# A change to a kernel

A Trainium2 kernel in raw Bass. Each change is traced through the code before it is run; then its result is given, and at the end why.

## The inputs

From the reference program:

~~~python
D_MODEL = 2048
BATCH = 1
SEQ = 256
DEPTH = 1
ATTN_WIDTH = D_MODEL // 2
ATTN_HEAD_DIM = 128
N_ATTN_HEADS = ATTN_WIDTH // ATTN_HEAD_DIM
SSM_WIDTH = D_MODEL - ATTN_WIDTH
SSM_HEAD_DIM = 64
N_SSM_HEADS = SSM_WIDTH // SSM_HEAD_DIM
N_SSM_GROUPS = 2
SSM_HEADS_PER_GROUP = N_SSM_HEADS // N_SSM_GROUPS
D_STATE = 128
SSM_CONV = 4
SSM_CHUNK = 256
SSM_CONV_CH = SSM_WIDTH + 2 * N_SSM_GROUPS * D_STATE
MOBA_BLOCK = 256
MOBA_TOPK = 3
MOBA_Q_CHUNK = 32
REL_BUCKETS = 32
REL_MAX_DIST = 128
FFN_DIM = 5632
FFN_CONV = 3
IN_COLS = 3 * ATTN_WIDTH + 2 * SSM_WIDTH + 2 * N_SSM_GROUPS * D_STATE + N_SSM_HEADS
EPS = 1e-6
GRID_W = 64
MEM_LEN = 256
NA_HEADS = 8
NA_HEAD_DIM = 128
NA_WIDTH = NA_HEADS * NA_HEAD_DIM
NA_ROWS_MAX = 8
NA_COLS = 16
MLA_HEADS = 8
MLA_Q_RANK = 512
MLA_KV_RANK = 256
MLA_NOPE_DIM = 128
MLA_ROPE_DIM = 64
MLA_V_DIM = 128
MLA_QK_DIM = MLA_NOPE_DIM + MLA_ROPE_DIM
MLA_WIDTH = MLA_HEADS * MLA_V_DIM
ROPE_THETA = 10000.0
Q_BLOCK = 128
X_HEADS = 4
def setup_inputs(seed=0):
    out = dict(first_inputs(seed))
    for name, value in second_inputs(seed + 1).items():
        if name != "x":
            out[name + "_2"] = value
    return out
def setup_inputs(seed=0):
    import zlib
    import numpy as np
    out = dict(_drawn_inputs(seed))
    spreads = {}
    factors = {'norm_mix_g': 2.761,
     'conv_ssm_b': 8.0,
     'd_skip': 4.111,
     'ssm_norm_g': 3.47,
     'norm_ffn_g': 3.278,
     'conv_ffn_b': 8.0,
     'ln_mix_2': 2.926,
     'q_norm_2': 8.0,
     'kv_norm_2': 4.916,
     'na_out_norm_2': 5.122,
     'mla_out_norm_2': 5.479,
     'ln_mem_2': 8.0,
     'mem_norm_2': 8.0,
     'ln_ffn_2': 5.037,
     'final_norm_2': 2.789}
    for name, (base, spread) in spreads.items():
        noise = np.random.default_rng([zlib.crc32(name.encode()), seed]).standard_normal(out[name].shape)
        drawn = base * np.exp(spread * noise) if base else spread * noise
        out[name] = __import__('jax').numpy.asarray(drawn.astype(out[name].dtype))
    for name, factor in factors.items():
        out[name] = (out[name] * factor).astype(out[name].dtype)
    return out
~~~

## The kernel

This version passes the check below. Parts that the changes do not touch are left out, as marked.

~~~python
from contextlib import ExitStack
import numpy as np
import concourse.bass as bass
from concourse import mybir
F32 = mybir.dt.float32
F32R = mybir.dt.float32r
I32 = mybir.dt.int32
ALU = mybir.AluOpType
ACT = mybir.ActivationFunctionType
AX_X = mybir.AxisListType.X
P = 128
D = 2048
S = 256
# ... lines 14 to 25 left out
REL = 512
GRID = 64
# ... lines 28 to 39 left out
G0, _g = {}, 0
for _name, _n in GROUPS:
    G0[_name] = _g
# ... lines 43 to 46 left out
ADA_AT, ADA_TURN, ADA_LAST, ADA_SEM = [], [], [], []
# ... lines 48 to 89 left out
NORM = {_n: _i + 1 for _i, _n in enumerate(["mem", "mix", "mixs", "moba", "ffn", "lnmix", "qkv", "na", "mla"])}
# ... lines 91 to 115 left out
def block_program(nc, stream, ada, xT, memT, vecs, consts, onehot, relb, rpb_dram, fin_row, out, rel_small,
                  rel_dram, k_dram, v_dram):
    ctx = ExitStack()
    with ctx:
        def sb(name, shape, dt=F32):
            return ctx.enter_context(nc.sbuf_tensor(name, shape, dt))
        def sem(name):
            return ctx.enter_context(nc.semaphore(name))
# ... lines 124 to 129 left out
        arena = sb("arena", [P, 15 * 1024])
        with nc.sbuf_tensor("work", [P, 4096], F32) as work, nc.sbuf_tensor("rstd", [P, 3 * S], F32) as rstd:
# ... lines 132 to 139 left out
        ones = sb("ones", [P, P])
        mod = sb("mod", [P, 6, 16])
        small = sb("small", [P, 64])
# ... lines 143 to 156 left out
        qx_r, kx_r = region(0, 16), region(2, 16)
# ... lines 158 to 168 left out
        ps = ctx.enter_context(nc.psum_tensor("ps", [P, 8, 512], F32))
        tab_row = stage_v[0:8, 0:REL]
        dt_row = stage_v[0:16, REL:REL + S]
        def xtok(t, lo, n):
            half, at = lo // 512, lo % 512
            return stage_v[:, lo:lo + n] if t == 0 else v_r[:, half, 512 + at:512 + at + n]
        scratch = arena[:, 14336:15360]
        row_a, row_b, row_c = rstd[:, 0:S], rstd[:, S:2 * S], rstd[:, 2 * S:3 * S]
# ... lines 177 to 180 left out
        EARLY4 = arena[:, 10240:11264]
        fin_ln = small[:, 48:64]
        fin_sq, fin_v, fin_u, fin_y = small[:, 48:56], small[:, 56:58], small[:, 58:60], small[:, 60:62]
# ... lines 184 to 187 left out
        def tok(i, t):
            return small[:, 40 + 4 * i + t:41 + 4 * i + t]
        tok_v, tok_u = small[:, 16:18], small[:, 18:20]
        TOKENS = {"na": small[:, 20:22], "mla": small[:, 22:24], "lnmem": small[:, 24:26], "lnffn": small[:, 40:42]}
# ... lines 192 to 195 left out
        def quad_turned_at(q):
            return ps[:, 4 + 2 * (q % 2):6 + 2 * (q % 2), :].rearrange("p b (c t) -> p (b c) t", t=S)
        def staging(k):
# ... lines 199 to 204 stand in the diff
            return sq[:, k % 2, 0:n * S].rearrange("p (c t) -> p c t", t=S)
        def tmp_of(k):
            return tmp[:, k % 2, :].rearrange("p (c t) -> p c t", t=S)
# ... lines 208 to 213 left out
        def early(k):
            return arena[:, 10240 + k * S:10240 + (k + 1) * S]
# ... lines 216 to 219 left out
        def stage(g):
            return arena[:, g * 1024:(g + 1) * 1024]
# ... lines 222 to 229 left out
        evac = [sem("evac0"), sem("evac1")]
# ... lines 231 to 234 left out
        fold_ready, dts_ready, zsq_ready = sem("fold_ready"), sem("dts_ready"), sem("zsq_ready")
# ... lines 236 to 242 left out
        reload_done, y_scaled = sem("reload_done"), sem("y_scaled")
# ... lines 244 to 260 left out
        r_ready, r_summed, row_ready = sem("r_ready"), sem("r_summed"), sem("row_ready")
        tok_ps, tok_ready = sem("tok_ps"), sem("tok_ready")
        last_res, last_sq = sem("last_res"), sem("last_sq")
        wa_pair, log_ready, root_ready = sem("wa_pair"), sem("log_ready"), sem("root_ready")
        fs_ready, fh_ready, fl_ready = sem("fs_ready"), sem("fh_ready"), sem("fl_ready")
        xr_ready, mod_scaled = sem("xr_ready"), sem("mod_scaled")
        taps_ready = sem("taps_ready")
# ... lines 268 to 273 stand in the diff
        def const(name, a=0, b=None):
            width = dict(CONST)[name]
# ... lines 276 to 284 left out
        def acc_tok(G):
            return ps[:, 2 * (G % 2):2 * (G % 2) + 2, :]
        def acc_b(c):
            return ps[:, 4 + 2 * c:6 + 2 * c, :].rearrange("p b (c t) -> p (b c) t", t=S)
        def ada_slot(n):
            at = ADA_AT[n] - 15360
            return arena[:, ADA_AT[n]:ADA_AT[n] + 1024] if at < 0 else work[:, 3072 + at:4096 + at]
# ... lines 292 to 305 left out
        def _(sp):
# ... lines 307 to 311 left out
            def ada_row(n):
# ... lines 313 to 320 left out
                if n == ADA_X:
                    sp.wait_ge(r_ready, NORM["mixs"])
# ... lines 323 to 391 left out
        def _(pool):
            pool.memset(ones[:, :], 1.0).then_inc(ones_ready, 1)
# ... lines 394 to 403 left out
        def _(act):
# ... lines 405 to 419 left out
            def group_done(halves):
                act.wait_ge(half_used, halves)
# ... lines 422 to 425 left out
            def square2(k, src, n=4):
                if k >= 2:
                    act.wait_ge(sq2_done, k - 1)
                act.activation(sq2(k, n), src, ACT.Square).then_inc(sq2_ready, 1)
            def res_quad(q):
                return res[:, 4 * q:4 * q + 4, :]
            def operand(name, q, at, free):
# ... lines 433 to 435 left out
                act.copy(a_hi[:, at:at + 4, :], tmp_of(k)).then_inc(ah_ready, 1)
            def load_bias(u, kind, h):
                slot = bias[:, u % 2, :]
                if kind == "moba":
                    for qt in range(2):
                        src = bass.AP(rel_dram.tensor, h * P * REL + S - 1 - P * qt, [[REL - 1, P], [1, seen(u, qt)]])
                        act.dma_start(slot[:, keys(u, qt)], src).then_inc(bias_landed[u % 2], 16)
                else:
                    act.dma_start(slot, rpb_dram[h]).then_inc(bias_landed[u % 2], 16)
            def exp_head(u):
                act.wait_ge(max_ready, u + 1)
                src = logit[:, u % 2, :] if u < 16 else ps[:, 4 + u % 2, :]
                for qt in range(2):
                    ins = act.activation(prob[:, u % 2, keys(u, qt)], src[:, keys(u, qt)],
                                         ACT.Exp, bias=small[:, 4 * (u % 2) + qt:4 * (u % 2) + qt + 1],
                                         scale=1.0 if u < 16 else 192 ** -0.5,
# ... lines 452 to 461 left out
            def head_operand(u, queries, at, gain, free):
# ... lines 463 to 466 left out
                act.activation(a_hi[:, at, :], o, ACT.Copy, scale=gain).then_inc(ah_ready, 1)
# ... lines 468 to 471 left out
            act.activation(small[:, 16:32], col("c", 0, 16), ACT.Silu).then_inc(c_ready, 1)
            memory = region(0, 16)
            def memory_pair(k):
                if k >= 4:
                    act.wait_ge(mem_low, k - 3)
                for j in range(2):
                    c = 2 * k + j
                    act.activation(mem_scaled(k)[:, j, :], memory[:, c, :], ACT.Copy, scale=col("mem_g", c))
                    ins = act.activation(a_hi[:, c, :], memory[:, c, :], ACT.Copy, scale=col("mem_g", c))
# ... lines 481 to 491 left out
            act.dma_start(con[:, :], consts).then_inc(s_const, 16)
            def spill_out(g):
# ... lines 494 to 499 stand in the diff
                t = tmp_of(k)
                for j in range(4):
                    c = 4 * q + j
                    ins = act.activation(t[:, j, :], t[:, j, :], ACT.Identity, bias=mod[:, 1, c:c + 1],
                                         scale=mod[:, 0, c:c + 1])
                ins.then_inc(tmp_ready, 1)
                operand("mix", q, 4 * q, 58 + 2 * q)
            for h in range(2, 64):
# ... lines 508 to 513 left out
                    act.wait_ge(rel_row, 1)
                    act.dma_start(rel_small, tab_row).then_inc(scr_stored, 16)
                if h in (29, 31, 33, 35):
# ... lines 517 to 533 stand in the diff
                    act.wait_ge(mod_scaled, 1)
                    mix_operand(0)
# ... lines 536 to 546 stand in the diff
            spill_out(7)
            for g in range(2):
                spill_out(g)
            hx, hb, hq = H0["xs"], H0["bz"], H0["qkv"]
            def rel_rows(j):
                dst = bass.AP(rel_dram.tensor, 2 * j * P * REL, [[REL, P], [P * REL, 2], [1, REL]])
                src = bass.AP(rel_small.tensor, 2 * j * REL, [[0, P], [REL, 2], [1, REL]])
                act.dma_start(dst, src).then_inc(scr_stored, 16)
            def first_taps(name, g, j, par):
                act.wait_ge(half_used, H0[name] + 8 * g + 8)
                for c in range(4):
                    act.activation(conv[:, par, c, :], acc(G0[name] + g)[:, c, :], ACT.Identity,
                                   scale=col("cs_w", 4 * (4 * j + c) + 3), bias=col("cs_b", 4 * j + c))\
# ... lines 560 to 563 left out
            def conv_silu(G, dst, par):
                act.wait_ge(evac[G % 2], G // 2 + 1)
                act.activation(dst, conv[:, par], ACT.Silu).then_inc(silu_ready, 1)
# ... lines 567 to 594 left out
            def qkv_out(g):
# ... lines 596 to 604 left out
                else:
                    j = g - 4
                    act.copy(v_r[:, :, 512 * j:512 * j + 512], acc_tok(G)).then_inc(evac[G % 2], 1)
# ... lines 608 to 661 left out
            act.wait_ge(r_summed, NORM["mixs"])
            rows2 = rstd[:, 0:2 * S]
            act.activation(rows2, ps[:, 6, :], ACT.Ln, scale=1.0 / 512, bias=small[:, 36:37]).then_inc(log_ready, 1)
            act.wait_ge(log_ready, 1)
            act.activation(rows2, rows2, ACT.Exp, scale=-0.5).then_inc(root_ready, 1)
# ... lines 667 to 702 left out
            act.wait_ge(r_summed, NORM["ffn"])
            act.activation(row_b, ps[:, 4, 0:S], ACT.Ln, scale=1.0 / D, bias=small[:, 36:37]).then_inc(log_ready, 1)
            act.wait_ge(log_ready, 2)
            act.activation(row_a, row_b, ACT.Exp, scale=-0.5).then_inc(root_ready, 1)
# ... lines 707 to 788 left out
            def res_turned(q):
                if q == 0:
                    act.wait_ge(tok_ready, 2)
# ... lines 792 to 833 left out
            def side(i):
# ... lines 835 to 842 left out
                if i in (14, 15):
                    j = i - 14
                    G = G0["ukv"] + 2 + j
                    group_done(H0["ukv"] + 3 + j)
                    if j == 0:
                        act.wait_ge(tok_ready, 3)
                    for t in range(2):
                        ins = act.activation(v2_r[:, t, 512 * j:512 * j + 512], acc_tok(G)[:, t, :], ACT.Copy,
                                             scale=tok(1, t))
# ... lines 852 to 871 left out
            hb2, hx = H0["wb2"], H0["xq"]
            his(hb2 + 5, 2)
# ... lines 874 to 881 stand in the diff
                residual_ready(from_)(q)
                for t in range(2):
# ... lines 884 to 912 left out
            def exp_x(u):
                act.wait_ge(max_ready, u + 1)
                for qt in range(2):
                    ins = act.activation(prob[:, u % 2, qt * S:(qt + 1) * S], ps[:, 4, qt * S:(qt + 1) * S],
                                         ACT.Exp, bias=small[:, 4 * (u % 2) + qt:4 * (u % 2) + qt + 1],
                                         scale=512 ** -0.5,
# ... lines 919 to 923 left out
            def xq_staged(x):
                if x == 0:
                    act.wait_ge(tok_ready, 4)
                stage_out(4 + x, G0["xq"] + x, hx + 8 * x + 8, lambda t: token("lnmem", t))
            def xo_high(q, src):
                act.wait_ge(half_used, hx + 26 + 2 * q)
                act.copy(a_hi[:, 4 * q:4 * q + 4, :], src).then_inc(ah_ready, 1)
# ... lines 931 to 972 left out
            def gate_silu(g, i=None):
                halves = hg + 8 * g + 8
                act.wait_ge(half_used, halves if i is None else i * 16 + halves)
                for t in range(2):
                    ins = act.activation(conv[:, g % 2, t, :], acc_tok(G0["gu"] + g)[:, t, 0:S], ACT.Silu,
                                         scale=tok(0, t))
                ins.then_inc(silu_ready, 1)
            his(hg + 12, 3)
            act.wait_ge(tok_ready, 5)
# ... lines 982 to 1001 left out
            def fin2_square(q, t):
                at = 2048 + q % 2 * 1024 + 512 * t
# ... lines 1004 to 1010 left out
            def fin2_scaled(t):
                act.wait_ge(fin_ready, t + 1)
                for q in range(2):
                    y = res_tok(q)[:, t, :]
                    act.activation(y, y, ACT.Copy, scale=fin_y[:, t:t + 1]).then_inc(out_scaled if q == 0 else out_own, 1)
# ... lines 1016 to 1028 left out
        def _(pe):
# ... lines 1030 to 1033 left out
            def half_T(h, out4, c0, first, last, chunks=4, i=None, step=0):
# ... lines 1035 to 1037 left out
                for k in range(2):
                    for f in range(chunks):
# ... lines 1040 to 1042 left out
                        pe.matmul(o, w_hi[:, h % SLOTS, w], a_lo[:, c0 + k, :], start=False, stop=False,
                                  skip_group_check=True)
# ... lines 1045 to 1130 left out
            def half_of(kind, name, n, per=8, c0=0, al=None):
                g, s = n // per, n % per
                G, h = G0[name] + g, H0[name] + n
                if s == 0:
                    pe.wait_ge(evac[G % 2], G // 2)
                if al is not None and s % 2 == 0:
                    al_quad(al + s // 2 + 1)
                if kind == "T":
                    half_T(h, acc(G), c0 + 2 * s, s == 0, s == per - 1)
                else:
                    half_N(h, acc_tok(G), c0 + 2 * s, s == 0, s == per - 1)
            def ada_sum(s, bank=7, at=0):
                pe.wait_ge(fold_ready, 2 * s + 2)
# ... lines 1144 to 1146 left out
                for r in range(4):
                    mm = pe.matmul(ps[32 * r:32 * r + 32, bank, at:at + 16], const("fold"), blocks[:, r, :],
                                   start=True, stop=True, skip_group_check=True)
                mm.then_inc(ada_summed, 1)
            def row_sums(name, *sums_):
                pe.wait_ge(r_ready, NORM[name])
                for o, parts in sums_:
                    for k, r in enumerate(parts):
                        mm = pe.matmul(o, ones[:, :], r, start=k == 0, stop=k == len(parts) - 1,
                                       skip_group_check=True)
                mm.then_inc(r_summed, 1)
            def token_sums(name, o, part_):
                pe.wait_ge(r_ready, NORM[name])
                for t in range(2):
                    mm = pe.matmul(o[:, t:t + 1], part_[:, t * P:(t + 1) * P], ones[:, 0:1], start=True, stop=True,
                                   skip_group_check=True)
                mm.then_inc(r_summed, 1)
            def transposed(src, o):
                for t in range(2):
# ... lines 1166 to 1172 stand in the diff
                    pe.matmul(ps[0:8, 1, 0:S], tab_rel, tab_hot[:, 0:S],
# ... lines 1174 to 1187 stand in the diff
                if n == 62:
                    ada_sum(1)
# ... lines 1190 to 1196 stand in the diff
            G, h = G0["dt"], H0["dt"]
            pe.wait_ge(evac[G % 2], G // 2)
            wait_half(h)
            wait_half(h + 1)
            o = acc_tok(G)[0:16, 0, 0:S]
            for k in range(16):
                w = slice(k * 16, (k + 1) * 16)
                pe.matmul(o, w_hi[:, h % 4, w], a_hi[:, k, :], start=k == 0, stop=False, skip_group_check=True)
                pe.matmul(o, w_hi[:, h % 4, w], a_lo[:, k, :], start=False, stop=False, skip_group_check=True)
                mm = pe.matmul(o, w_lo[:, h % SLOTS, w], a_hi[:, k, :], start=False, stop=k == 15,
                               skip_group_check=True)
            mm.then_inc(half_used, 2)
            def turn_steps():
                pe.wait_ge(dt_copied, 1)
                for t in range(2):
                    mm = pe.transpose(acc_tok(G0["dt"])[:, 1, 16 * t:16 * t + 16], dt_row[:, t * P:(t + 1) * P],
                                      ident[0:16, 0:16])
                mm.then_inc(dt_turned, 1)
            for n in range(24):
# ... lines 1216 to 1219 left out
                half_of("T", "bz", n)
# ... lines 1221 to 1231 left out
            pe.wait_ge(fold_ready, 7)
# ... lines 1233 to 1241 left out
            for g in range(2):
                pe.matmul(ps[:, 4 + g, 0:S], bc_r[:, g, 0:P], bc_r[:, 2 + g, :], start=True, stop=True,
                          skip_group_check=True)
                pe.matmul(ps[:, 4 + g, S:S + P], bc_r[:, g, P:S], bc_r[:, 2 + g, P:S], start=True,
                          stop=True, skip_group_check=True).then_inc(gram_ready, 1)
            def segment(h):
# ... lines 1248 to 1255 left out
                for k, r in enumerate((seg_hi, seg_lo)):
                    mm = pe.matmul(o[:, P:S], ones_r[:, :], r[:, h % 2, S:S + P], start=False, stop=k == 1,
                                   skip_group_check=True)
# ... lines 1259 to 1285 left out
            def scores(u):
# ... lines 1287 to 1289 left out
                if u == 1:
                    pe.wait_ge(fold_ready, ADA_X // 16)
# ... lines 1292 to 1295 left out
                for qt in range(2):
                    o = ps[:, 4 + u % 2, keys(u, qt)]
                    a = slice(qt * P, (qt + 1) * P)
                    if u < 16:
                        mm = pe.matmul(o, q_r[:, h, a], k_r[:, h, 0:seen(u, qt)], start=True, stop=True,
                                       skip_group_check=True)
                    else:
                        pe.matmul(o, qn_r[:, h, a], kn_r[:, h, :], start=True, stop=False, skip_group_check=True)
                        mm = pe.matmul(o, ckv_r[:, h // 2, a], ckv_r[:, 6 + h % 2, :], start=False, stop=True,
                                       skip_group_check=True)
# ... lines 1306 to 1309 left out
            def turn(u):
# ... lines 1311 to 1314 left out
                if u < 8:
                    for kt, qt in ((0, 0), (0, 1), (1, 1)):
                        at = keys(u, qt).start + kt * P
# ... lines 1318 to 1364 left out
            for p in range(2):
                for s in range(4):
# ... lines 1367 to 1369 left out
                    for k in range(2):
                        for f in range(2 * p, 2 * p + 2):
                            w = slice(k * 512 + f * P, k * 512 + (f + 1) * P)
                            o, c = acc(G)[:, f, :], 2 * s + k
                            pe.matmul(o, w_hi[:, h % SLOTS, w], a_hi[:, c, :], start=c == 0 and f % 2 == 0, stop=False,
                                      skip_group_check=True)
# ... lines 1376 to 1384 left out
            pe.wait_ge(row_ready, 2)
            pe.wait_ge(r_ready, NORM["ffn"])
# ... lines 1387 to 1396 left out
            mm.then_inc(r_summed, 1)
# ... lines 1398 to 1413 left out
            def down(name, hs0):
# ... lines 1415 to 1437 left out
                def last_step(n):
                    pe.wait_ge(hl_ready, hs0 + n + 1)
                    for t in range(2):
                        a = slice(t * P, (t + 1) * P)
                        for s in range(4):
# ... lines 1443 to 1446 left out
                            for k in range(2):
                                w = slice(k * 512, k * 512 + 512)
                                pe.matmul(o, a_hi[:, c0 + k, a], w_hi[:, h % SLOTS, w], start=False, stop=False,
                                          skip_group_check=True)
                                pe.matmul(o, a_lo[:, c0 + k, a], w_hi[:, h % SLOTS, w], start=False, stop=False,
                                          skip_group_check=True)
# ... lines 1453 to 1499 left out
            def rotate(G, chunks):
                pe.wait_ge(evac[G % 2], G // 2)
                for j, c in enumerate(chunks):
                    mm = pe.matmul(acc(G)[:, j, :], const("rot"), ckv_r[:, c, :], start=True, stop=True,
                                   skip_group_check=True)
# ... lines 1505 to 1512 left out
            pe.wait_ge(row_ready, 3)
# ... lines 1514 to 1529 left out
            pe.matmul(ps[:, 5, 0:S], const("rot"), ckv_r[:, 6, :], start=True, stop=True,
                      skip_group_check=True).then_inc(rot_ready, 1)
# ... lines 1532 to 1537 left out
            pe.wait_ge(row_ready, 4)
# ... lines 1539 to 1580 left out
            pe.wait_ge(tok_ready, 3)
            scores(8)
            for u in range(8, 24):
# ... lines 1584 to 1589 left out
                if u == 18:
                    pe.wait_ge(row_ready, 5)
# ... lines 1592 to 1602 left out
            def xq_half(n):
                half_of("N", "xq", n, al=al_before("lnmem") if n < 8 else None)
            def xo_half(n):
# ... lines 1606 to 1609 left out
                if g == 0 and s % 2 == 0:
                    al_quad(al_before("xo") + s // 2 + 1)
                half_N(H0["xo"] + n, acc_tok(G), 2 * s, s == 0, s == 7)
# ... lines 1613 to 1618 stand in the diff
                        mm = pe.matmul(ps[:, 4, qt * S:(qt + 1) * S], qx_r[:, 4 * x + c, qt * P:(qt + 1) * P],
                                       kx_r[:, 4 * x + c, :], start=c == 0, stop=c == 3, skip_group_check=True)
                mm.then_inc(s_ready, 1)
# ... lines 1622 to 1629 left out
            def values_x(u):
# ... lines 1631 to 1636 left out
                for c in range(4):
                    for kt in range(2):
                        w = slice((4 * x + c) * P, (4 * x + c + 1) * P)
                        mm = pe.matmul(x_out()[:, c, :], vx_r[:, kt, w], probT[:, u % 2, kt * S:(kt + 1) * S],
                                       start=kt == 0, stop=kt == 1, skip_group_check=True)
# ... lines 1642 to 1648 stand in the diff
                if n % 8 == 7 and n < 32:
                    turn_x(24 + n // 8)
                if n % 8 == 1 and n > 8:
# ... lines 1652 to 1658 left out
            for n in range(16):
                half_of("N", "gu", n, al=al_before("lnffn") if n < 8 else None)
            groups("N", "gu", 2, 22)
            down("down2", 22)
        @block.vector
        def _(dve):
# ... lines 1665 to 1672 left out
            def ada_narrow(n):
# ... lines 1674 to 1697 left out
                at = 32 * (hs % 2) + 16 * u
# ... lines 1699 to 1703 left out
                else:
                    ins.then_inc(fold_ready, 1)
                    dve.wait_ge(fold_ready, hs + 1)
            def ada_row(n):
# ... lines 1708 to 1711 left out
                if k == 0 and hs >= 2:
                    dve.wait_ge(fold_ready, hs - 1 if n < NARROW else hs)
# ... lines 1714 to 1727 left out
            def fold_half(hs, sums):
                s, p = hs // 2, hs % 2
                at = 13312 if hs >= 10 else 12288 if hs == 8 else 11264
                t = arena[:, at:at + 1024]
                dve.wait_ge(fold_ready, hs) if hs else None
# ... lines 1733 to 1736 left out
                dve.tensor_reduce(folded[:, s % 2, 32 * p:32 * p + 32], t.rearrange("p (b i) -> p b i", i=32), AX_X,
                                  ALU.add).then_inc(fold_ready, 1)
# ... lines 1739 to 1743 left out
            def ada_mod(s, bank=7, at=0):
                dve.wait_ge(ada_summed, s + 1)
                sl = ADA_ORDER[s]
                dve.tensor_tensor(mod[:, s, :], ps[:, bank, at:at + 16], col("b_ada", 16 * sl, 16), ALU.add)\
                   .then_inc(mod_ready, 1)
                dve.wait_ge(mod_ready, s + 1)
                if sl in (1, 4):
                    g = col("mix_g" if sl == 1 else "ffn_g", 0, 16)
                    dve.scalar_tensor_tensor(out=mod[:, s, :], in0=mod[:, s, :], scalar=1.0, in1=g,
                                             op0=ALU.add, op1=ALU.mult).then_inc(mod_scaled, 1)
                    dve.wait_ge(mod_scaled, 1 if sl == 1 else 2)
            def root(v, u, y):
                link(dve.tensor_scalar(u.bitcast(I32), v.bitcast(I32), 1, None, ALU.logical_shift_right))
                settle()
                link(dve.tensor_scalar(y.bitcast(I32), u.bitcast(I32), -1.0, float(0x5F3759DF), ALU.mult,
                                       ALU.add))
                settle()
                for _ in range(3):
                    link(dve.scalar_tensor_tensor(out=u, in0=v, scalar=-0.5, in1=y, op0=ALU.mult,
                                                  op1=ALU.mult))
                    settle()
                    link(dve.tensor_tensor(u, u, y, ALU.mult))
                    settle()
                    link(dve.scalar_tensor_tensor(out=y, in0=u, scalar=1.5, in1=y, op0=ALU.add,
                                                  op1=ALU.mult))
                    settle()
            def means(name, *sums_):
                dve.wait_ge(r_summed, NORM[name])
# ... lines 1772 to 1774 left out
            def add_up(k, dst, n=4):
                dve.wait_ge(sq2_ready, k + 1)
                dve.tensor_reduce(dst, sq2(k, n).rearrange("p c t -> p t c"), AX_X, ALU.add).then_inc(sq2_done, 1)
            def joined(k, first, dst):
                dve.wait_ge(sq2_done, k + 1)
                dve.tensor_reduce(dst, first.rearrange("p (c t) -> p t c", t=S), AX_X, ALU.add).then_inc(r_ready, 1)
            def parts_ready(k):
                dve.wait_ge(sq2_done, k + 1)
                dve.engine_nop().then_inc(r_ready, 1)
            def low(name, q, at, src):
                dve.wait_ge(ah_ready, al_before(name) + q + 1)
                dve.tensor_tensor(a_lo[:, at:at + 4, :], src, a_hi[:, at:at + 4, :].bitcast(F32),
                                  ALU.subtract).then_inc(al_ready, 1)
            def low_of_ring(name, q, at):
                low(name, q, at, tmp_of(tmp_before(name) + q))
            def res_quad(q):
                return res[:, 4 * q:4 * q + 4, :]
            def token_scaled(name, q, n):
                if q >= 2:
# ... lines 1794 to 1801 stand in the diff
                        ins = dve.transpose(y[:, :, :, 32 * a:32 * a + 32], x[:, :, :, 32 * b:32 * b + 32])
                return ins
            def stage_turned(k, G, dst):
                dve.wait_ge(evac[G % 2], G // 2 + 1)
                turned(staging(k), dst).then_inc(staged_turned, 1)
            def quad_in(name, q):
                if q >= 2:
                    dve.wait_ge(al_ready, al_before(name) + q - 1)
                turned(res_tok(q), quad_turned_at(q)).then_inc(quad_turned, 1)
# ... lines 1811 to 1817 left out
            def out_residual(q, G, halves, name=None):
                dve.wait_ge(half_used, halves)
                for t in range(2):
                    y = res_tok(q)[:, t, :]
                    ins = dve.scalar_tensor_tensor(out=y, in0=acc_tok(G)[:, t, :], scalar=token(name, t) if name else 1.0,
# ... lines 1823 to 1825 left out
            def token_norm(name, n):
# ... lines 1827 to 1833 left out
                dve.engine_nop().then_inc(tok_ready, 1)
            def out_rows(dst, G, row, halves, n=4):
                dve.wait_ge(half_used, halves)
                dve.tensor_tensor(dst, acc(G)[:, 0:n, :], over_chunks(row, n), ALU.mult).then_inc(evac[G % 2], 1)
            def tok_copy(at, n, src, width=2):
                dve.wait_ge(tok_ps, n)
                dve.tensor_copy(small[:, at:at + width],
                                ps[:, 7, src:src + width * P].rearrange("p (t n) -> p t n", n=P)[:, :, 0])\
                   .then_inc(tok_ready, 1)
            def front(u):
                dve.wait_ge(s_ready, u + 1)
                src = ps[:, 4 + u % 2, :]
                neg = small[:, 4 * (u % 2):4 * (u % 2) + 2]
                lo = keys(u, 0).start
                if u < 16:
# ... lines 1849 to 1856 left out
                    src = logit[:, u % 2, :]
# ... lines 1858 to 1881 left out
            def heads_sum(n, src, dst):
                dve.wait_ge(hsq_ready, n)
                dve.tensor_reduce(dst, src.rearrange("p c t -> p t c"), AX_X, ALU.add).then_inc(r_ready, 1)
# ... lines 1885 to 1912 left out
            def convolve(dst, src, w, b, taps, signal, extra=None, first=None):
# ... lines 1914 to 1917 left out
                for shift in range(1, taps):
                    if first is None or shift > 1:
                        settle(extra)
                    for c in range(4):
                        if first is not None and shift == 1:
                            dve.wait_ge(tap_ready, first + c // 2 * 2 + 2)
                        ins = dve.scalar_tensor_tensor(out=dst[:, c, shift:S], in0=src[:, c, 0:S - shift],
                                                       scalar=w(c, taps - 1 - shift),
                                                       in1=dst[:, c, shift:S], op0=ALU.mult, op1=ALU.add)
# ... lines 1927 to 1935 left out
            dve.engine_nop().then_inc(evac[G % 2], 1)
            link(dve.memset(tab_row[:, S:REL], MASKED))
            dve.memset(small[:, 36:37], EPS)
# ... lines 1939 to 1946 left out
            add_up(0, early(0))
            add_up(1, early(1))
# ... lines 1949 to 1951 left out
            dve.tensor_copy(tab_row[:, 0:S], ps[0:8, 1, 0:S]).then_inc(rel_row, 1)
            add_up(2, early(2))
# ... lines 1954 to 1974 stand in the diff
                    if q == 3:
                        joined(7, EARLY4, row_b)
                if h == 40:
                    boundary(0)
                if h == 43:
                    means("mix", (ps[:, 6, 0:S], D))
                    root(ps[:, 6, 0:S], ps[:, 6, S:2 * S], row_a)
                if h == 62:
                    boundary(1)
                ada_rows(rows_by(h))
                if h in (45, 48):
                    q = (45, 48).index(h)
# ... lines 1987 to 2004 left out
            dve.tensor_copy(dt_row, acc_tok(G)[0:16, 0, 0:S]).then_inc(dt_copied, 1)
# ... lines 2006 to 2020 left out
            dve.wait_ge(fold_ready, 6)
# ... lines 2022 to 2090 left out
            dve.engine_nop().then_inc(r_ready, 1)
# ... lines 2092 to 2142 left out
            dve.engine_nop().then_inc(row_ready, 1)
# ... lines 2144 to 2172 left out
            dve.engine_nop().then_inc(evac[G % 2], 1)
            dve.wait_ge(r_summed, NORM["ffn"])
            dve.engine_nop().then_inc(sq2_done, 1)
# ... lines 2176 to 2238 left out
            dve.wait_ge(fold_ready, 10)
# ... lines 2240 to 2299 left out
            root(v1, u1, row_c)
            link(dve.scalar_tensor_tensor(out=v2, in0=v2, scalar=1.0 / D, in1=row_c, op0=ALU.mult, op1=ALU.mult))
            settle()
            link(dve.tensor_tensor(v2, v2, row_c, ALU.mult))
            settle()
            link(dve.tensor_scalar(v2, v2, EPS, None, ALU.add))
            settle()
            root(v2, u2, row_b)
            dve.tensor_tensor(row_a, row_b, row_c, ALU.mult).then_inc(row_ready, 1)
# ... lines 2309 to 2315 stand in the diff
            add_up(K0["qkv"] + 1, part(1), n=2)
            parts_ready(21)
            def win2_out(dst, g):
                stage_turned(g - 2, win2_group(g), dst)
# ... lines 2320 to 2337 left out
            def turned_in_banks(n, G, chunks):
# ... lines 2339 to 2345 left out
                dve.engine_nop().then_inc(rot_done, 1)
            turned_key()
            win2_out(q_r[:, 4:8, :], 3)
            means("qkv", (ps[:, 6, 0:S], 512), (ps[:, 6, S:2 * S], 256))
            root(ps[:, 6, :], ps[:, 5, :], rstd[:, S:3 * S])
# ... lines 2351 to 2357 stand in the diff
                for t in range(2):
                    ins = dve.tensor_scalar(dst[:, t, :], acc_tok(G)[:, t, :], tok(i, t), None, ALU.mult)
# ... lines 2360 to 2364 left out
            def side(i):
# ... lines 2366 to 2370 left out
                if i == 9:
                    out_rows(qn_r[:, 0:4, :], G0["uq"] + 1, row_b, hq2 + 4)
                if i == 10:
                    out_rows(qn_r[:, 4:8, :], G0["uq"] + 2, row_b, hq2 + 6)
                if i == 11:
                    turned_in_banks(2, G0["rot"], 4)
                if i == 13:
                    out_rows(kn_r[:, 4:8, :], G0["ukv"] + 1, row_c, hk2 + 2)
                if i in (20, 22, 26, 30):
                    mix_out("wa2", (20, 22, 26, 30).index(i), "na")
# ... lines 2381 to 2386 left out
            for u in range(8, 24):
# ... lines 2388 to 2404 left out
                if u == 17:
                    dve.wait_ge(r_summed, NORM["na"])
                    dve.tensor_scalar(tok_v, ps[:, 6, S:S + 2], 1.0 / 1024, EPS, ALU.mult, ALU.add).then_inc(row_ready, 1)
                    dve.wait_ge(row_ready, 5)
                    root(tok_v, tok_u, TOKENS["na"])
            late_low(23)
            heads_sum(24, qn_r, part(0))
            dve.wait_ge(r_summed, NORM["mla"])
# ... lines 2413 to 2415 left out
            root(v, u, TOKENS["mla"])
# ... lines 2417 to 2422 left out
                    turned_low("lnmem", q - 1)
            turned_low("lnmem", 3)
# ... lines 2425 to 2433 stand in the diff
                    xo_low(2, x_out())
                dve.wait_ge(s_ready, u + 1)
                neg = small[:, 4 * (u % 2):4 * (u % 2) + 2]
                link(dve.tensor_reduce(neg, ps[:, 4, :].rearrange("p (q k) -> p q k", q=2), AX_X, ALU.max,
                                       negate=True))
# ... lines 2439 to 2444 stand in the diff
            ho = H0["xo"]
            def xo_out(q):
# ... lines 2447 to 2461 left out
            def gated(g):
                G, base = G0["gu"] + g, 25 + g + 1
                dve.wait_ge(silu_ready, base)
                dve.tensor_tensor(conv[:, g % 2, 2:4, :], acc_tok(G)[:, :, S:2 * S], conv[:, g % 2, 0:2, :], ALU.mult)                   .then_inc(evac[G % 2], 1)
# ... lines 2466 to 2492 left out
            def last_out(q, t):
                dve.wait_ge(tok_done, 2 * t + q - 1)
                token_residual(q, t, acc_tok(G0["down2"] + q)).then_inc(last_y, 1)
# ... lines 2496 to 2556 left out
    after = (p[:, None] > p[None, :]).astype(np.float32)
# ... lines 2558 to 2576 left out
def _near(rpb):
# ... lines 2578 to 2582 left out
    row, at = np.broadcast_arrays(7 + r - 2 * qt - q // GRID, np.clip(15 - c + k, 0, 30))
# ... lines 2584 to 2624 left out
    turned = lambda x: x[0].T.reshape(16, P, S).transpose(1, 0, 2)
# ... lines 2626 to 2644 left out
~~~

## The check

Each version is built for the chip and then run in the instruction-level simulator with its race detector on. The run must end, and the outputs must be finite and agree with the reference within bounds. A version can fail by a data race, a semaphore race, a deadlock, NaN or inf, wrong values, a read of memory that it has not written, or a refusal by the build. The simulator fills memory that was never written with NaN and refuses most reads of bytes that still belong to an earlier tile.

## Change 1, to the kernel above

~~~diff
--- before.py
+++ after.py
@@ -199,6 +199,9 @@
             at = k % 2 * 1024
             s = arena[:, 12288 + at:13312 + at] if k < 4 else work[:, at:at + 1024]
             return s.rearrange("p (t n) -> p t n", t=2)
+        def key_stage(g):
+            at = 12288 + g * 1024 if g < 2 else g * 1024
+            return arena[:, at:at + 1024].rearrange("p (t n) -> p t n", t=2)
         def over_chunks(row, n):
             return row.unsqueeze(1).broadcast_to([P, n, S])
         def sq2(k, n=4):
@@ -268,6 +271,7 @@
         fg_ready, hsq_ready = sem("fg_ready"), sem("hsq_ready")
         staged_turned = sem("staged_turned")
         ckv_high, ckv_low = sem("ckv_high"), sem("ckv_low")
+        keys_landed, keys_turned = sem("keys_landed"), sem("keys_turned")
         tsq_ready, quad_turned = sem("tsq_ready"), sem("quad_turned")
         def col(name, i=0, n=1):
             return vec[:, V0[name] + i:V0[name] + i + n]
@@ -494,6 +498,13 @@
                 G = G0["xk"] + g
                 act.wait_ge(evac[G % 2], G // 2 + 1)
                 act.dma_start(k_dram[g] if g < 4 else v_dram[g - 4], stage(g)).then_inc(spill[g], 16)
+            MEMORY_OUT = (10, 18, 26, 34, 42, 50, 57)
+            def memory_out(g):
+                G = G0["xk"] + g
+                st = stage(g).rearrange("p (t n) -> p t n", t=2)
+                for t in range(2):
+                    ins = act.activation(st[:, t, :], acc_tok(G)[:, t, :], ACT.Copy, scale=tok(0, t))
+                ins.then_inc(evac[G % 2], 1)
             def mix_operand(q):
                 k = tmp_before("mix") + q
                 act.wait_ge(xr_ready, q + 1)
@@ -517,17 +528,13 @@
                     q = (29, 31, 33, 35).index(h)
                     act.wait_ge(s_res[q], 16)
                     square2(K0["mix"] + q, res_quad(q))
-                if h in (44, 50, 57):
-                    g = (44, 50, 57).index(h)
-                    group_done(40 + 8 * g)
-                    G = G0["xv"] + g
+                if h in MEMORY_OUT:
+                    g = MEMORY_OUT.index(h)
+                    group_done(8 + 8 * g)
                     if g == 0:
                         act.wait_ge(tok_ready, 1)
-                    st = stage(4 + g).rearrange("p (t n) -> p t n", t=2)
-                    for t in range(2):
-                        ins = act.activation(st[:, t, :], acc_tok(G)[:, t, :], ACT.Copy, scale=tok(0, t))
-                    ins.then_inc(evac[G % 2], 1)
-                    if g == 2:
+                    memory_out(g)
+                    if g == 6:
                         spill_out(6)
                 if h == 61:
                     act.wait_ge(mod_ready, 2)
@@ -536,11 +543,7 @@
                 if h == 62:
                     mix_operand(1)
             group_done(64)
-            G = G0["xv"] + 3
-            st = stage(7).rearrange("p (t n) -> p t n", t=2)
-            for t in range(2):
-                ins = act.activation(st[:, t, :], acc_tok(G)[:, t, :], ACT.Copy, scale=tok(0, t))
-            ins.then_inc(evac[G % 2], 1)
+            memory_out(7)
             mix_operand(2)
             his(67, 1)
             mix_operand(3)
@@ -874,8 +877,8 @@
             act.wait_ge(r_ready, NORM["mla"])
             act.wait_ge(al_ready, al_before("mla") + 8)
             for j in range(4):
-                act.dma_start(kx_r[:, 4 * j:4 * j + 4, :], k_dram[j].rearrange("p (c t) -> p c t", t=S))\
-                   .then_inc(reload_done, 16)
+                act.dma_start(key_stage(j), k_dram[j].rearrange("p (t n) -> p t n", t=2)).then_inc(keys_landed, 16)
+            for j in range(4):
                 act.dma_start(vx_r[:, :, 512 * j:512 * j + 512], v_dram[j].rearrange("p (t n) -> p t n", t=2))\
                    .then_inc(reload_done, 16)
             def squares(name, q, from_):
@@ -1166,7 +1169,6 @@
                     mm = pe.transpose(o[:, t * P:(t + 1) * P], src[:, t * P:(t + 1) * P], ident)
                 mm.then_inc(tok_ps, 1)
             ident = const("ident")
-            early4 = [early(k) for k in range(4)]
             for n in range(64):
                 if n == 2:
                     pe.wait_ge(rel_landed, 32)
@@ -1174,14 +1176,17 @@
                               start=True, stop=True).then_inc(rel_ps, 1)
                 if n == 8:
                     pe.wait_ge(ones_ready, 1)
-                    row_sums("mem", (ps[:, 7, 0:S], early4))
+                    pe.wait_ge(r_ready, NORM["mem"])
+                    for t in range(2):
+                        for k in range(4):
+                            mm = pe.matmul(ps[:, 7, t:t + 1], early(k)[:, t * P:(t + 1) * P], ones[:, 0:1], start=k == 0,
+                                           stop=k == 3, skip_group_check=True)
+                    mm.then_inc(r_summed, 1)
                 if n == 8:
                     pe.wait_ge(rel_row, 1)
                 if n == 40:
                     pe.wait_ge(s_const, 16)
-                    pe.wait_ge(row_ready, 1)
-                    pe.wait_ge(fold_ready, 2)
-                    transposed(row_c, ps[:, 7, S:2 * S])
+                    pe.wait_ge(tok_ready, 1)
                     ada_sum(0)
                 if n == 43:
                     row_sums("mix", (ps[:, 6, 0:S], [row_b]))
@@ -1190,7 +1195,7 @@
                 if n < 8:
                     pe.wait_ge(mem_low, n + 1)
                 if n < 32:
-                    half_of("T", "xk", n)
+                    half_of("N", "xk", n)
                 else:
                     half_of("N", "xv", n - 32)
             groups("T", "xs", 0, 2, al=al_before("mix"))
@@ -1613,6 +1618,7 @@
             def scores_x(u):
                 x = u - 24
                 pe.wait_ge(staged_turned, 5 + x)
+                pe.wait_ge(keys_turned, 2 * x + 2)
                 pe.wait_ge(exp_done, u)
                 for qt in range(2):
                     for c in range(4):
@@ -1642,7 +1648,7 @@
                 mm.then_inc(o_ready, 1)
             for n in range(8):
                 xq_half(n)
-            pe.wait_ge(reload_done, 128)
+            pe.wait_ge(reload_done, 64)
             for n in range(40):
                 if n % 8 == 4 and n < 32:
                     scores_x(24 + n // 8)
@@ -1794,8 +1800,8 @@
                     dve.wait_ge(al_ready, al_before(name) + q - 1)
                 dve.tensor_tensor(tmp_of(tmp_before(name) + q), res_quad(q), over_chunks(row_a, 4), ALU.mult)\
                    .then_inc(xr_ready, 1)
-            def turned(src, dst):
-                for a in range(4):
+            def turned(src, dst, rows=range(4)):
+                for a in rows:
                     for b in range(4):
                         x = src[32 * a:32 * a + 32].rearrange("p t (c n) -> p c t n", c=4)
                         y = dst[32 * b:32 * b + 32].rearrange("p c (t n) -> p c t n", t=2)
@@ -1954,21 +1960,13 @@
             add_up(3, early(3))
             parts_ready(3)
             ada_rows(4)
-            v, u = ps[:, 7, 0:S], ps[:, 7, S:2 * S]
+            v, u = ps[:, 7, 0:2], ps[:, 7, 2:4]
             means("mem", (v, D))
-            root(v, u, row_c)
+            root(v, u, small[:, 40:42])
             dve.engine_nop().then_inc(row_ready, 1)
-            def boundary(s):
-                ada_mod(s)
-                if s == 0:
-                    tok_copy(40, 1, S)
-                    dve.wait_ge(tok_ready, 1)
+            dve.engine_nop().then_inc(tok_ready, 1)
+            boundary = ada_mod
             for h in range(7, 64):
-                if h % 8 == 0 and h <= 32:
-                    g = h // 8 - 1
-                    G = G0["xk"] + g
-                    st = stage(g).rearrange("p (c t) -> p c t", t=S)
-                    out_rows(st, G, row_c, h)
                 if h in (30, 32, 34, 36):
                     q = (h - 30) // 2
                     add_up(K0["mix"] + q, early(q))
@@ -2309,7 +2307,7 @@
             dve.wait_ge(row_ready, 3)
             hw2 = H0["win2"]
             out_rows(ckv_r[:, 0:4, :], win2_group(0), row_a, hw2 + 8)
-            tok_copy(40, 3, 0, 4)
+            tok_copy(40, 2, 0, 4)
             out_rows(ckv_r[:, 4:7, :], win2_group(1), row_a, hw2 + 16, 3)
             dve.wait_ge(tok_ready, 2)
             add_up(K0["qkv"], part(0))
@@ -2351,7 +2349,7 @@
             dve.engine_nop().then_inc(row_ready, 1)
             win2_out(k_r[:, 0:4, :], 4)
             win2_out(k_r[:, 4:8, :], 5)
-            tok_copy(44, 4, S)
+            tok_copy(44, 3, S)
             dve.wait_ge(tok_ready, 3)
             def out_tok(dst, G, i, halves):
                 dve.wait_ge(half_used, halves)
@@ -2425,9 +2423,17 @@
             token_norm("lnmem", 8)
             def xo_low(q, src):
                 low("xo", q, 4 * q, src)
+            def keys_half(g, part_):
+                if g == 0 and part_ == 0:
+                    dve.wait_ge(keys_landed, 64)
+                turned(key_stage(g), kx_r[:, 4 * g:4 * g + 4, :], rows=(2 * part_, 2 * part_ + 1)).then_inc(keys_turned, 1)
+            keys_half(0, 0)
+            keys_half(0, 1)
             for x in range(4):
                 u = 24 + x
                 stage_turned(u - 20, G0["xq"] + x, qx_r[:, 4 * x:4 * x + 4, :])
+                if x < 3:
+                    keys_half(x + 1, 0)
                 if x == 2:
                     xo_low(0, qx_r[:, 0:4, :])
                 if x == 3:
@@ -2439,6 +2445,8 @@
                 settle()
                 dve.tensor_scalar(neg, neg, 512 ** -0.5, None, ALU.mult).then_inc(max_ready, 1)
                 back(u)
+                if x < 3:
+                    keys_half(x + 1, 1)
                 if x == 2:
                     xo_low(1, qx_r[:, 4:8, :])
             xo_low(3, x_out())
~~~

### Trace

1. Hunks in order.
- `key_stage(g)`: arena 12288 and 13312 for g = 0, 1; arena 2048 and 3072 for g = 2, 3.
- Semaphores `keys_landed`, `keys_turned`.
- ACT `memory_out(g)`: token-scaled evacuation into `stage(g)`, with `evac`.
- ACT loop: evacuations at h = 10, 18, 26, 34, 42, 50, 57, waiting for `8 + 8 * g`; group 7 after the loop.
- ACT reload: keys go to `key_stage` on `keys_landed`; values stay on `reload_done`.
- PE n = 8: memory sums per token into `ps[:, 7, 0:2]`.
- PE n = 40: `transposed(row_c, ...)` and two waits go; `tok_ready` 1 comes in.
- PE: "xk" becomes kind "N".
- `scores_x` waits for `keys_turned`; `reload_done` 128 becomes 64.
- `turned` gains `rows`.
- DVE: the root runs on 2 columns into `small[:, 40:42]`, one more nop follows, `boundary = ada_mod`, and `out_rows` for xk goes.
- `tok_copy` thresholds become 2 and 3.
- DVE `keys_half` calls are placed around the four cross heads.

2. Memory statistic. The old `row_sums` made one `r_summed` increment, and the new `mm.then_inc(r_summed, 1)` makes one. `early(k)` gives 128 tokens per t as stationary columns and `ones[:, 0:1]` moves, so `ps[:, 7, t]` holds token sums. Does the t = 1 start harm t = 0? It clears the bank's bits, not its data, and the t = 0 group has already stopped. Nothing is lost.

3. `root(v, u, small[:, 40:42])`: v and u are in PSUM, y in SBUF. Each step has at most one PSUM tensor (`in0=v, in1=y`; `u, u, y`; `in0=u, in1=y`). PSUM writes are 4 bytes wide. `settle()` follows the last y, then come the nops for `row_ready` and `tok_ready`. `tok(0, t)` is `small[:, 40 + t]`, exactly y's two columns. The ACT read is covered by `tok_ready` 1.

4. n = 40 lost `row_ready` 1 and `fold_ready` 2. The first kept PE from overwriting bank 7 before root ended; the `tok_ready` nop stands after root too. The second recurs inside `ada_sum(0)`: `pe.wait_ge(fold_ready, 2 * s + 2)` = 2.

5. Counts. One `transposed` is gone, so `tok_ps` is one lower: 3→2 and 4→3. `tok_ready` loses the boundary copy and gains the nop, so `tok_ready` 2 and 3 still match.

6. Do the xk banks collide with the rel matmul in bank 1 at n = 2? `rel_row` is awaited only at n = 8, so that order needs group 0 in banks 2 and 3. The group numbering is left out. `acc_tok(G)` uses banks 2·(G%2) and the next one; `acc` is not printed, but its groups share the `evac[G % 2]` handshake. Changing T to N then moves no bank pair. Chunk order is unchanged (c0 + 2s), and `mem_low` n + 1 still precedes each of halves 0 to 7.

7. Deadlock test for the early ACT waits. At h = 10 ACT waits for `half_used` 8 and `tok_ready` 1. DVE reaches that nop after `r_summed`, which PE issues at n = 8, needing halves 0 to 7 and sums of squares that ACT makes before h = 10. At n = 16 PE needs the evacuation of g = 0, done at h = 10. Middle: n = 40 (g = 5) needs g = 3, done at h = 34 on `half_used` 32. Last: n = 56 (g = 7) needs g = 5, done at h = 50 on 48; h = 57 waits for 56. DVE's h = 30 to 36 waits are for ACT squares at h = 29 to 35, and ACT's h = 34 wait needs only halves up to 31. No cycle shows, given that each h makes the high part of half h + 3; that line is left out.

8. Could a `spill_out` precede its own evacuation on ACT? The printed calls are 6 after `memory_out(6)`, 7 after `memory_out(7)`, and then 0 and 1. Any calls for 2 to 5 are in left-out lines.

9. Ownership of `stage(g)`. Stages 0 to 3 lie over `memory`, whose printed readers are ACT copies earlier in ACT's queue. `half_used` 8 implies `mem_low` 8. Stage 4 is now written at h = 42, not 44, and its old `tok_ready` wait also ordered it behind DVE's h = 40. Does an adaptation slot lie at arena 4096 to 8192 then? `ADA_AT` is left out; no printed line puts one there. This stays open but unsupported.

10. Reload layout. The spill stores `p (t n)` and the reload reads `p (t n)`, so bytes agree. `turned` with rows (0, 1) then (2, 3) covers all 16 block pairs. The operands have the same form as in `stage_turned`, with an arena source as in `staging(k)` for k < 4. Blocks are 32×32, as the Trainium skill's Vector engine page has them for that transpose, and they start here at partitions 0, 32, 64, 96.

11. Overlap: `qx_r = region(0, 16)`. The allocation unit is left out, but `memory = region(0, 16)` and the two live 16-chunk arrays suggest `qx_r` at 0 to 4096 and `kx_r` at 4096 to 8192. Then `key_stage(2)` is `qx_r` chunks 8 to 11 and `key_stage(3)` chunks 12 to 15. DVE order: halves (0,0), (0,1); x = 0 writes chunks 0 to 3, then (1,0), (1,1); x = 1 writes 4 to 7, then (2,0), (2,1); x = 2 writes 8 to 11, after stage 2 was read, then (3,0), (3,1); x = 3 writes 12 to 15, after stage 3 was read. VectorE is strict FIFO and these are write-after-read pairs separated by other Vector work. The placement holds.

12. Semaphores. `keys_landed`: four DMAs × 16 = 64, awaited only as the full total, so partial counts cannot pass it. `reload_done`: four × 16 = 64. `keys_turned` is 2 before x = 0, then 4, 6, 8, against waits of `2 * x + 2` = 2, 4, 6, 8. `scores_x(25)` at n = 12 needs `back(24)` finished on DVE, whose PE turn comes at n = 7. No cycle.

13. Is the landing space free? The DMAs follow `r_ready` for "mla" and `al_ready` + 8, so attention operands and `qn_r` have been read. `staging(k)` at 12288 is for k < 4, all turned earlier; k = 4 to 7 use `work`. PE still reads `part(0)` after that `r_ready`; its place is left out, as is the target of `squares`. `scratch` at 14336 is clear of the new range 12288 to 14336.

14. Weighing. Counts, layouts, operand rules and queue orders agree. The riskiest new access is `key_stage(2)` and `key_stage(3)` under `qx_r`; it closes by `if x < 3: keys_half(x + 1, 1)` standing before the next `stage_turned`. What remains is unseen placement: ADA slots, `part`, the target of `squares`. Should one of those overlap, a data race would be met first. The forecast is a pass.

Verdict before the run: it passes the check (chance of passing: 77 in 100).

### Result

The version failed with a data race.

~~~text
RaceCondition: Single-core race (core 0)
WRITE(arena) without proper synchronization with prior op READ(arena) which is DVE instruction #1767, but this WRITE is only synchronized with DVE instructions through #1766.
Prior Instruction I-16545 : DVE StreamTranspose out=[dt.float32@arena_set+6208:[[15360, 32], [128, 8], [1, 32]]] in=[dt.float32@arena_set+985088:[[15360, 32], [128, 4], [512, 2], [1, 32]]] 
Current Instruction I-16556 : DVE StreamTranspose out=[dt.float32@arena_set+985088:[[15360, 32], [128, 8], [1, 32]]] in=[dt.float32@work_set+64:[[4096, 32], [128, 4], [512, 2], [1, 32]]] 
~~~

## Trying a fix

The prior `READ(arena)` starts at 985088 = 64 × 15360 + 2048: partition 64, column 2048, in `key_stage(2)`. Its output 6208 = 4096 + 8·256 + 64 identifies, with `kx_r` likely at 4096, `keys_half(2, 1)` at `a = 2`, `b = 0`. The current WRITE has the same address and reads `work` + 64: `stage_turned` for `x = 2`, at `a = 0`, `b = 2`, into `qx_r` chunks 8 to 11. The added `keys_half(x + 1, 1)` puts that read last in pass `x = 1`, and no Vector wait follows covering it: synchronization stops at #1766, the read is #1767. Step 11 took queue order for completion. A repair can await both halves before the overwrite. `key_stage(3)` and `x = 3` have the same slip. Waiting in the loop keeps the staging places.

~~~diff
--- before.py
+++ after.py
@@ -2432,4 +2432,6 @@
             for x in range(4):
                 u = 24 + x
+                if x >= 2:
+                    dve.wait_ge(keys_turned, 2 * x + 2)
                 stage_turned(u - 20, G0["xq"] + x, qx_r[:, 4 * x:4 * x + 4, :])
                 if x < 3:
~~~

Before `x = 2` six halves have been issued and before `x = 3` eight, so waits for 6 and 8 are met by increments already in the same queue and cannot deadlock. Each increment sits on the last transpose of its half, so all eight reads are covered. Later increments follow these waits, so the counts stay sound. No space or count changes. The remaining risk is a hidden conflict later in the kernel or wrong values; the layouts appear right. Chance of passing: 86 in 100.

The patched version passed the check.

The run confirms that the two Vector waits remove the reported race and that no other fault shows in the check; the patched version was not run on a chip. It cures the fault with real completion waits and keeps the whole change. Only the pair at `x` = 2 was reported, and the wait for 8 at `x` = 3 was not tested alone. The printed code shows no further place to mend.

## Why change 1 failed

A Vector write over bytes that an earlier Vector instruction reads needs a completion wait or an explicit drain for this checker. Before the change the keys came by DMA straight into `kx_r`, so no Vector read of `key_stage` stood in the way.

Only the checker appears to object. In the Trainium skill's Vector engine model, a change of output quadrant holds an instruction until all earlier Vector instructions finish, and these transposes change it each time. On a chip: not run.

The trace in hindsight. Step 11 found the right overlap and the right pair, then closed it with "VectorE is strict FIFO and these are write-after-read pairs separated by other Vector work". The separation was assumed. At `x` = 1 no Vector instruction stands between `keys_half(2, 1)` and the next `stage_turned`: the three `xo_low` calls printed in the loop body run at `x` = 2 (two of them) and 3.

The printed code showed the need for a completion wait: `root` puts `settle()` after each dependent Vector instruction, and `ada_mod` waits on its own `mod_ready`. Step 12 counted `keys_turned` correctly but saw only PE's waits in `scores_x`; none was on the Vector engine.

Step 14 named program order again as the closing line. It also placed the possible race in unseen buffers, though it lay in the access it called riskiest.

To carry over. When a change makes one buffer reuse another's bytes on the same Vector queue, find for each write-after-read pair an explicit drain between the two, or a wait before the write that covers a semaphore increment raised by the reading instruction or by a later compute instruction on that queue, as here by the last transpose of the half. The wait may be on that increment itself or on one that another engine raises after waiting for it. Program order alone does not satisfy this checker for such a pair.
